# A change to a kernel

A Trainium2 kernel in Tile. Each change is traced through the code before it is run; then its result is given, and at the end why.

## The inputs

From the reference program:

~~~python
D_MODEL = 1024
BATCH = 1
SEQ = 1024
DEPTH = 2
N_MIXERS = 4
N_PER_MIXER = tuple((DEPTH - m + N_MIXERS - 1) // N_MIXERS for m in range(N_MIXERS))
PLE_DIM = 256
ROPE_THETA = 10000.0
EPS = 1e-6
Q_BLOCK = 128
D_FF = (-((-8 * D_MODEL) // 3) + 255) // 256 * 256
GLA_HEADS = 4
GLA_DK = D_MODEL // 2
GLA_DV = D_MODEL
GLA_HK = GLA_DK // GLA_HEADS
GLA_HV = GLA_DV // GLA_HEADS
GLA_RANK = 16
GLA_TAU = 16.0
GLA_CHUNK = 64
GLA_IN = 2 * GLA_DK + 2 * GLA_DV + 2 * GLA_RANK
DIFF_HEAD_DIM = 64
DIFF_HEADS = D_MODEL // (2 * DIFF_HEAD_DIM)
DIFF_IN = 3 * D_MODEL
SSD_D_INNER = 2 * D_MODEL
SSD_HEAD_DIM = 64
SSD_HEADS = SSD_D_INNER // SSD_HEAD_DIM
SSD_GROUPS = 8
SSD_STATE = 128
SSD_CONV = 5
SSD_CHUNK = 128
SSD_CONV_DIM = SSD_D_INNER + 2 * SSD_GROUPS * SSD_STATE
SSD_IN = SSD_D_INNER + SSD_CONV_DIM + 2 * SSD_HEADS
DIL_PAIRS = ((128, 1), (512, 4), (2048, 16))
DIL_GROUPS = len(DIL_PAIRS)
DIL_HEADS = 16
DIL_HEAD_DIM = 64
DIL_IN = 3 * DIL_GROUPS * DIL_WIDTH
~~~

The reference program's inputs, by name, type and shape:

~~~text
x: float32 [1, 1024, 1024]
p: float32 [2, 1, 1024, 256]
norm_mix: float32 [2, 1024]
norm_ffn: float32 [2, 1024]
ffn_w_in: float32 [2, 1024, 5632]
ffn_w_out: float32 [2, 2816, 1024]
ple_norm: float32 [2, 1024]
ple_w_gate: float32 [2, 1024, 1024]
ple_w_proj: float32 [2, 256, 1024]
gla_w_in: float32 [1, 1024, 3104]
gla_w_gate_f: float32 [1, 16, 512]
gla_b_gate_f: float32 [1, 512]
gla_w_gate_b: float32 [1, 16, 512]
gla_b_gate_b: float32 [1, 512]
gla_g_out: float32 [1, 256]
gla_w_out: float32 [1, 1024, 1024]
diff_w_in: float32 [1, 1024, 3072]
diff_g_q: float32 [1, 2, 64]
diff_g_k: float32 [1, 2, 64]
diff_lam_q1: float32 [1, 64]
diff_lam_k1: float32 [1, 64]
diff_lam_q2: float32 [1, 64]
diff_lam_k2: float32 [1, 64]
diff_g_sub: float32 [1, 128]
diff_w_out: float32 [1, 1024, 1024]
ssd_w_in: float32 [0, 1024, 6208]
ssd_conv_w: float32 [0, 5, 4096]
ssd_conv_b: float32 [0, 4096]
ssd_dt_bias_f: float32 [0, 32]
ssd_a_log_f: float32 [0, 32]
ssd_dt_bias_b: float32 [0, 32]
ssd_a_log_b: float32 [0, 32]
ssd_d: float32 [0, 32]
ssd_g_norm: float32 [0, 2048]
ssd_w_out: float32 [0, 2048, 1024]
dil_w_in: float32 [0, 1024, 9216]
dil_g_q: float32 [0, 3, 64]
dil_g_k: float32 [0, 3, 64]
dil_w_out: float32 [0, 1024, 1024]
~~~

## The kernel

This version passes the check below. Parts that the changes do not touch are left out, as marked.

~~~python
import itertools
import math
from contextlib import ExitStack
import concourse.bass as bass
import concourse.tile as tile
from concourse import mybir
from concourse._compat import with_exitstack
F32 = mybir.dt.float32
F32R = mybir.dt.float32r
U32 = mybir.dt.uint32
AF = mybir.ActivationFunctionType
ALU = mybir.AluOpType
AX = mybir.AxisListType
PSUM = bass.MemoryType.PSUM
DRAM = bass.MemoryType.DRAM
P = 128
S = 1024
D = 1024
KT = D // P
NT = S // P
DFF = 2816
NJ = DFF // P
NG = NJ // 2
EPS = 1e-6
GH = 4
GDV = 256
CH = 64
NC = S // CH
TAU = 16.0
Q_SCALE = 128 ** -0.5
PACE = 3.1
DH = 8
LAMBDA_INIT = 0.8 - 0.6 * math.exp(-0.3)
ATT_SCALE = 64 ** -0.5
ALL = slice(None)
def f32(ap):
    return ap.bitcast(F32)
def sl(i, n=P):
    return slice(i * n, (i + 1) * n)
def both(pair, *idx):
    return pair[0][idx], pair[1][idx]
@with_exitstack
# ... lines 43 to 52 left out
):
# ... lines 54 to 56 left out
    const = ctx.enter_context(tc.tile_pool(name="const", bufs=1))
    praw = ctx.enter_context(tc.tile_pool(name="praw", bufs=4))
    pw = ctx.enter_context(tc.tile_pool(name="pw", bufs=6))
    ph = ctx.enter_context(tc.tile_pool(name="ph", bufs=8))
    tiny = ctx.enter_context(tc.tile_pool(name="tiny", bufs=4))
    psA = ctx.enter_context(tc.tile_pool(name="psA", bufs=2, space=PSUM))
    psB = ctx.enter_context(tc.tile_pool(name="psB", bufs=4, space=PSUM))
    dram = ctx.enter_context(tc.tile_pool(name="dram", bufs=1, space=DRAM))
    ident = const.tile([P, P], F32, name="ident")
    nc.sync.dma_start(ident, c_ident)
    identr = const.tile([P, P], F32R, name="identr")
    nc.vector.tensor_copy(identr, ident)
    mhalf = const.tile([P, 8], F32, name="mhalf")
    nc.vector.memset(mhalf, -0.5)
    def ptA(name):
        return psA.tile([P, 2, 512], F32, tag="A", name=name)
    def ptB(name):
        return psB.tile([P, 512], F32, tag="B", name=name)
    def ht(name, shape=None):
        return ph.tile([P] + (shape or [D]), F32, tag="h", name=name)
    def rawt(name, shape=None):
        return praw.tile([P] + (shape or [D]), F32, tag="raw", name=name)
    def open_pool(name, side="left"):
        return tc.alloc_tile_pool(name=name, bufs=1, side=side, reuse_waits="tile")
    def hi_lo(src, hi, lo, lo_eng=None):
        nc.scalar.copy(hi, src)
        (lo_eng or nc.vector).tensor_tensor(lo, src, f32(hi), ALU.subtract)
    def load_w(fill, shape, name, pool=None, tag="w", bufs=6, lo_eng=None):
        raw = rawt(name + "_raw", shape)
        for dst, src in fill(raw):
            nc.sync.dma_start(dst, src)
        hi = (pool or pw).tile([P] + shape, F32R, tag=tag, name=name + "_hi", bufs=bufs)
        lo = (pool or pw).tile([P] + shape, F32R, tag=tag, name=name + "_lo", bufs=bufs)
        hi_lo(raw, hi, lo, lo_eng or nc.gpsimd)
        return hi, lo
    def w_cols(w, k0, nk, c0, ncol):
        return w[k0 * P:(k0 + nk) * P, c0:c0 + ncol].rearrange("(k p) f -> p k f", p=P)
    def load_cols(w, k0, nk, c0, ncol, name):
        return load_w(lambda r: [(r, w_cols(w, k0, nk, c0, ncol))], [nk, ncol], name)
    def mm3(ps, lhs, rhs, start, stop):
        (lh, ll), (rh, rl) = lhs, rhs
        nc.tensor.matmul(ps, lh, rl, start=start, stop=False)
        nc.tensor.matmul(ps, ll, rh, start=False, stop=False)
        nc.tensor.matmul(ps, lh, rh, start=False, stop=stop)
    def rstd_of(ss, n, scale, name):
        r = tiny.tile([P, n], F32, tag=f"rstd{n}", name=name)
        nc.gpsimd.tensor_scalar(r, ss, scale, EPS, ALU.mult, ALU.add)
        nc.gpsimd.tensor_tensor(r, r, mhalf[:, :n], op=ALU.pow)
        return r
    def load_g(row, name):
        g = const.tile([P, D], F32, tag="grow", name=name)
        nc.sync.dma_start(g, row.partition_broadcast(P))
        return g
    def transpose_t(xn, hi, lo, name):
        for j in range(2):
            ps = ptB(f"{name}_tp{j}").rearrange("p (k t) -> p k t", t=P)
            for i in range(4):
                nc.tensor.transpose(ps[:, i, :], xn[:, sl(j * 4 + i)], ident)
            hi_lo(ps, hi[:, sl(j, 4), :], lo[:, sl(j, 4), :])
    def norm_t(h, g, hilo, name):
        xn = rawt(name + "_xn")
        ss = tiny.tile([P, 1], F32, tag="ss", name=name + "_ss")
        nc.scalar.activation(xn, h, AF.Square, accum_out=ss)
        r = rstd_of(ss, 1, 1.0 / D, name + "_r")
        nc.vector.scalar_tensor_tensor(xn, h, r, g, ALU.mult, ALU.mult)
        transpose_t(xn, hilo[0], hilo[1], name)
    def half_tiles(pool, half, name):
        return tuple(pool.tile([P, KT, 512], F32R, tag=f"x{half}{i}", name=f"{name}{half}{i}") for i in range(2))
    def hx_t(hx, t):
        return both(hx[t // 4], ALL, ALL, sl(t % 4))
    def hx_kt(hx, k, t):
        return both(hx[t // 4], ALL, k, sl(t % 4))
    def hx_k(hx, k, half):
        return both(hx[half], ALL, k)
    def dump(i, h):
        if dbg is not None:
            for t in range(NT):
                nc.sync.dma_start(dbg[i, sl(t), :], h[t])
    def gla(hx, hx_pool, norm_half):
        w_in, w_out = gla_w_in[0], gla_w_out[0]
        pool = open_pool("gla")
        mf = pool.tile([P, P], F32, name="mf")
        nc.sync.dma_start(mf, c_mask)
        reset = pool.tile([P, 512], F32, name="reset")
        nc.vector.memset(reset, 1.0)
        nc.vector.memset(reset.rearrange("p (c i) -> p c i", i=P)[:, :, 0:1], 0.0)
        scores = pool.tile([P, NT, P], F32, name="scores")
        ob = pool.tile([P, NT, GDV], F32, name="ob")
        wg = pool.tile([64, 512], F32, name="wg")
# ... lines 146 to 148 left out
        bg = const.tile([P, 2, GH], F32, name="bg")
        nc.sync.dma_start(bg[:, 0, :], gla_b_gate_f[0].rearrange("(h p) -> p h", p=P))
        nc.sync.dma_start(bg[:, 1, :], gla_b_gate_b[0].rearrange("(h p) -> p h", p=P))
        gout = pool.tile([P, GDV], F32, name="gout")
        nc.sync.dma_start(gout, gla_g_out[0].partition_broadcast(P))
        rs = const.tile([P, GH, NT], F32, name="rs")
        o_dram = dram.tile([S, D], F32, name="o_dram")
        r_dram = dram.tile([S, D], F32, name="r_dram")
        zT = pool.tile([64, S], F32, name="zT")
# ... lines 158 to 161 left out
        wz = tuple(pw.tile([P, KT, 64], F32R, tag="w", name=f"wz{i}") for i in range(2))
        hi_lo(zraw, wz[0], wz[1], nc.gpsimd)
        for half in range(2):
# ... lines 165 to 170 left out
        class W:
            def __init__(self, c0, ncol, name):
                self.c0, self.ncol, self.name = c0, ncol, name
                self.nk = 1024 // ncol
                self.raw, self.pair = {}, {}
            def load(self):
                for i in range(KT // self.nk):
                    self.raw[i] = rawt(f"{self.name}_raw{i}", [self.nk, self.ncol])
                    nc.sync.dma_start(self.raw[i], w_cols(w_in, i * self.nk, self.nk, self.c0, self.ncol))
            def split(self, i):
                pair = tuple(pw.tile([P, self.nk, self.ncol], F32R, tag="w", name=f"{self.name}_{i}{j}") for j in range(2))
                raw = self.raw.pop(i)
                nc.scalar.copy(pair[0], raw)
                for c in (sl(0, self.nk // 2), sl(1, self.nk // 2)):
                    nc.gpsimd.tensor_tensor(pair[1][:, c], raw[:, c], f32(pair[0][:, c]), ALU.subtract)
                self.pair[i] = pair
            def parts(self):
                return range(KT // self.nk)
            def at(self, k):
                return both(self.pair[k // self.nk], ALL, k % self.nk)
        def trans_proj(w, dst, key, nm):
            t = ht(nm + "T", [2, 512])
            dst[key] = t.rearrange("p a b -> p (a b)")
            ps = ptA(nm + "ps")
            for half in range(2):
                for k in range(KT):
                    mm3(ps[:, half, :], w.at(k), hx_k(hx, k, half), k == 0, k == KT - 1)
                    yield 0.65
            nc.scalar.copy(t, ps)
        def tok_proj(w, emit, nm):
            for g in range(NT - 2, -1, -2):
                ps = ptA(nm + f"ps{g}").rearrange("p a (b f) -> p (a b) f", f=GDV)
                for i in (1, 0):
                    for k in range(KT):
                        mm3(ps[:, i, :], hx_kt(hx, k, g + i), w.at(k), k == 0, k == KT - 1)
                        if k % 2:
                            yield 0.65
                emit(g, ps[:, 0:2, :])
        def v_out(h):
            def emit(t, ps):
                v = pool.tile([P, 2, GDV], F32, tag="v", name=f"v{h}_{t}", bufs=7)
                nc.scalar.copy(v, ps)
                vt[h, t], vt[h, t + 1] = v[:, 0, :], v[:, 1, :]
            return emit
        def r_out(h):
            def emit(t, ps):
                r = pool.tile([P, 2, GDV], F32, tag="r", name=f"r{h}_{t}", bufs=2)
                nc.scalar.copy(r, ps)
                nc.sync.dma_start(r_dram[t * P:(t + 2) * P, sl(h, GDV)].rearrange("(b p) f -> p b f", p=P), r)
            return emit
# ... lines 221 to 248 left out
        def gates(h, d):
            B = ht(f"B{h}_{d}")
# ... lines 251 to 279 left out
            m = pool.tile([P, 3, NT], F32, tag="mid", name=f"mid{h}_{d}", bufs=4)
# ... lines 281 to 288 left out
        st = {}
        cur = {}
        def prep(h, d, t):
# ... lines 292 to 294 left out
            ex = pool.tile([P, 2, P], F32, tag="ex", name="ex" + nm, bufs=2)
# ... lines 296 to 299 left out
            qk = tuple(pool.tile([P, 2, P], F32R, tag=f"qk{i}", name=f"qk{i}{nm}", bufs=3) for i in range(2))
            hi_lo(ex, qk[0], qk[1])
            vv = tuple(pool.tile([P, GDV], F32R, tag=f"vv{i}", name=f"vv{i}{nm}", bufs=2) for i in range(2))
            st["x", h, d, t] = (ex, qk, vv)
        def score(h, d, t):
# ... lines 305 to 308 left out
            ku = tuple(pool.tile([P, P], F32R, tag=f"ku{i}", name=f"ku{i}{nm}", bufs=2) for i in range(2))
# ... lines 310 to 316 left out
            else:
                nc.vector.copy_predicated(scores[:, t, :], mf.bitcast(U32), sp[:, :P])
                pT = tuple(pool.tile([P, P], F32R, tag=f"p{i}", name=f"p{i}{nm}", bufs=2) for i in range(2))
                hi_lo(scores[:, t, :], pT[0], pT[1])
                st["p", h, d, t] = pT
        def update(h, d, t, last):
# ... lines 323 to 331 left out
            w = pool.tile([P, GDV], F32, tag="wst", name="wst" + nm, bufs=2)
# ... lines 333 to 337 left out
            s2 = tuple(pool.tile([P, GDV], F32R, tag=f"s{i}", name=f"s{i}{nm}", bufs=2) for i in range(2))
# ... lines 339 to 341 left out
        def output(h, d, t):
# ... lines 343 to 355 left out
            o = pool.tile([P, GDV], F32, tag="o", name="o" + nm, bufs=2)
# ... lines 357 to 362 left out
            nc.sync.dma_start(o_dram[sl(t), sl(h, GDV)], o)
        def run(gen):
            for _ in gen:
                pass
# ... lines 367 to 374 left out
        def pump(amount):
            nonlocal due
            due += amount
            while due > 0:
                c = next(filler, None)
                if c is None:
                    return
                due -= c
        E = mybir.EngineType
# ... lines 384 to 422 left out
        def gate_t(t):
            o, r = rawt(f"go{t}o", [GH, GDV]), rawt(f"go{t}r", [GH, GDV])
            nc.sync.dma_start(o.rearrange("p a b -> p (a b)"), o_dram[sl(t), :])
            nc.sync.dma_start(r.rearrange("p a b -> p (a b)"), r_dram[sl(t), :])
            nc.scalar.activation(r, r, AF.Silu)
            for h in range(GH):
                nc.vector.scalar_tensor_tensor(o[:, h, :], o[:, h, :], rs[:, h, t:t + 1], r[:, h, :], ALU.mult, ALU.mult)
            return o.rearrange("p a b -> p (a b)")
        return hs, out_tiles(hs, wo, gate_t, "go"), pool
    def out_tiles(hs, wo, source, nm):
        src, pair = {}, {}
        for i in range(NT + 2):
            if i < NT:
                src[i] = source(i)
            if 1 <= i <= NT:
                pair[i - 1] = tuple(pw.tile([P, KT, P], F32R, tag="w", name=f"{nm}t{i}{j}") for j in range(2))
# ... lines 439 to 448 left out
    def ffn(layer, hs, hx, hx_pool):
        w_in, w_out = ffn_w_in[layer], ffn_w_out[layer]
        left = open_pool(f"ffn{layer}")
        acts, wos = {}, {}
        def in_proj(j):
            nm = f"f{layer}_{j}"
            ws = [load_cols(w_in, 0, KT, c + j * P, P, f"{nm}w{i}") for i, c in enumerate((0, DFF))]
            pair = tuple(left.tile([P, S], F32R, tag="act", name=f"{nm}a{i}", bufs=6) for i in range(2))
            wos[j] = load_w(lambda r: [(r, w_out[sl(j), :])], [D], nm + "o", left, "wo", 4)
            sil = left.tile([P, 2, 512], F32, tag="sil", name=nm + "sil", bufs=2)
            pss = []
            for w in ws:
                ps = ptA(nm + "ps")
                for half in range(2):
                    for k in range(KT):
                        mm3(ps[:, half, :], both(w, ALL, k), hx_k(hx, k, half), k == 0, k == KT - 1)
                pss.append(ps)
            for half in range(2):
                nc.scalar.activation(sil[:, half, :], pss[0][:, half, :], AF.Silu)
                nc.vector.tensor_tensor(sil[:, half, :], sil[:, half, :], pss[1][:, half, :], ALU.mult)
                hi_lo(sil[:, half, :], pair[0][:, sl(half, 512)], pair[1][:, sl(half, 512)])
            acts[j] = pair
        def out_tile(g, t):
            for n in range(2):
                ps = ptB(f"f{layer}o{g}_{t}_{n}")
                cs = sl(n, 512)
                for i, j in enumerate((2 * g, 2 * g + 1)):
                    mm3(ps, both(acts[j], ALL, sl(t)), both(wos[j], ALL, cs), i == 0, i == 1)
                nc.vector.tensor_tensor(hs[t][:, cs], hs[t][:, cs], ps, ALU.add)
        for j in range(NJ):
            in_proj(j)
            if j >= 2 and j % 2 == 0:
                for t in range(NT):
                    out_tile(j // 2 - 1, t)
        hx_pool.release()
        def tiles():
            for t in range(NT):
                out_tile(NG - 1, t)
                yield t
        return tiles(), left
    def ple_weights(layer):
        right = open_pool(f"plew{layer}", "right")
        wgt = [load_w(lambda r, k=k: [(r, ple_w_gate[layer][sl(k), :])], [D], f"pg{layer}{k}", right, f"pg{k}", 2)
               for k in range(KT)]
        wpr = [load_w(lambda r, k=k: [(r, ple_w_proj[layer][sl(k), :])], [D], f"pp{layer}{k}") for k in range(2)]
        return right, wgt, wpr
    def ple_norm_t(layer, h, g, t, scr):
        nm = f"pn{layer}{t}"
        pair = tuple(scr.tile([P, KT, P], F32R, tag=f"pn{i}", name=f"{nm}{i}", bufs=2) for i in range(2))
        norm_t(h, g, pair, nm)
        pt = scr.tile([P, 256], F32, tag="pt", name=nm + "pt", bufs=2)
        nc.sync.dma_start(pt, p[layer, 0][sl(t), :])
        ps = ptB(nm + "pps")
        for i in range(2):
            nc.tensor.transpose(ps[:, sl(i)], pt[:, sl(i)], ident)
        pp = tuple(scr.tile([P, 256], F32R, tag=f"pp{i}", name=f"{nm}pp{i}", bufs=2) for i in range(2))
        hi_lo(ps[:, 0:256], pp[0], pp[1])
        return pair, pp
    def ple_t(layer, h, t, normed, wgt, wpr, scr):
        nm = f"pl{layer}{t}"
        pair, pp = normed
        sig = scr.tile([P, 2, 512], F32, tag="sig", name=nm + "sig")
        ps = ptA(nm + "g")
        for n in range(2):
            for k in range(KT):
                mm3(ps[:, n, :], both(pair, ALL, k), both(wgt[k], ALL, sl(n, 512)), k == 0, k == KT - 1)
            nc.scalar.activation(sig[:, n, :], ps[:, n, :], AF.Sigmoid)
        for n in range(2):
            pps = ptB(f"{nm}p{n}")
            for k in range(2):
                mm3(pps, both(pp, ALL, sl(k)), both(wpr[k], ALL, sl(n, 512)), k == 0, k == 1)
            nc.vector.tensor_tensor(sig[:, n, :], sig[:, n, :], pps, ALU.mult)
            nc.vector.tensor_tensor(h[:, sl(n, 512)], h[:, sl(n, 512)], sig[:, n, :], ALU.add)
    def diff(hx, close_hx, h_dram):
        w_in, w_out = diff_w_in[0], diff_w_out[0]
        pool = open_pool("diff")
        o_dram = dram.tile([S, D], F32, name="od_dram")
        gqk = pool.tile([P, 256], F32, name="gqk")
        nc.sync.dma_start(gqk[:, 0:128], diff_g_q[0].rearrange("a b -> (a b)").partition_broadcast(P))
        nc.sync.dma_start(gqk[:, 128:256], diff_g_k[0].rearrange("a b -> (a b)").partition_broadcast(P))
        nc.vector.tensor_scalar(gqk[:, 0:128], gqk[:, 0:128], ATT_SCALE, None, ALU.mult)
        gsub = pool.tile([P, P], F32, name="gsub")
        nc.sync.dma_start(gsub, diff_g_sub[0].partition_broadcast(P))
        nc.vector.tensor_scalar(gsub, gsub, 1.0 - LAMBDA_INIT, None, ALU.mult)
        lam = rawt("lam", [6, 64])
        for i, a in enumerate((diff_lam_q1, diff_lam_q2, diff_lam_k1, diff_lam_k2)):
            nc.sync.dma_start(lam[:, i, :], a[0].partition_broadcast(P))
        nc.vector.tensor_tensor(lam[:, 4:6, :], lam[:, 0:2, :], lam[:, 2:4, :], ALU.mult)
        ls = const.tile([P, 2], F32, name="ls")
        nc.vector.tensor_reduce(ls, lam[:, 4:6, :], AX.X, ALU.add)
        nc.scalar.activation(ls, ls, AF.Exp)
        neglam = const.tile([P, 1], F32, name="neglam")
        nc.vector.tensor_tensor(neglam, ls[:, 1:2], ls[:, 0:1], ALU.subtract)
        nc.vector.tensor_scalar(neglam, neglam, -LAMBDA_INIT, None, ALU.add)
        N = DH * NT
        wq, wv, kst, qs, vs, st = {}, {}, {}, {}, {}, {}
        raws = {}
        g4 = lambda z: z.rearrange("p (g d) -> p g d", d=64)
        sw = lambda z: z.rearrange("p (g s d) -> p g s d", s=2, d=32)
        def load_raw(hh, i):
            if hh >= DH:
                return
            if i < 2:
                r = rawt(f"dqk{hh}{i}_raw", [4, 256])
                nc.sync.dma_start(r[:, :, 0:P], w_cols(w_in, 4 * i, 4, hh * P, P))
                nc.sync.dma_start(r[:, :, P:256], w_cols(w_in, 4 * i, 4, D + hh * P, P))
            else:
                r = rawt(f"dv{hh}_raw", [KT, P])
                nc.sync.dma_start(r, w_cols(w_in, 0, KT, 2 * D + hh * P, P))
            raws[hh, i] = r
        def split_hi(hh, i):
            if hh >= DH:
                return
            shape = [KT, P] if i == 2 else [4, 256]
            src, tag = (ph, "h") if i == 0 and hh % 2 == 0 else (pw, "w")
            pair = tuple(src.tile([P] + shape, F32R, tag=tag, name=f"dw{hh}{i}{j}") for j in range(2))
            wq[hh, i] = pair
            nc.scalar.copy(pair[0], raws[hh, i])
        def split_lo(hh, i, eng, part=None):
            if hh >= DH:
                return
            pair, raw = wq[hh, i], raws[hh, i]
            c = ALL if part is None else sl(part, raw.shape[1] // 2)
            eng.tensor_tensor(pair[1][:, c], raw[:, c], f32(pair[0][:, c]), ALU.subtract)
        def att_s(i):
            h, t = divmod(i, NT)
            pss = []
            for c in range(2):
                ps = ptA(f"da{h}_{t}s{c}")
                for n in range(2):
                    for s in range(2):
                        nc.tensor.matmul(ps[:, n, :], qs[i][:, c, :], kst[h][:, 2 * c + s, sl(n, 512)],
                                         start=s == 0, stop=s == 1)
                pss.append(ps)
            mx = tiny.tile([P, 2], F32, tag="mx", name=f"da{i}mx")
            l = tiny.tile([P, 2], F32, tag="l", name=f"da{i}l")
            st["s", i] = (pss, mx, l, [])
        def att_max(i):
            pss, mx, l, es = st["s", i]
            for c in range(2):
                nc.vector.tensor_reduce(mx[:, c:c + 1], pss[c], AX.XY, ALU.max, negate=True)
        def att_exp(i, c):
            pss, mx, l, es = st["s", i]
            e = ph.tile([P, 2, 512], F32, tag="h", name=f"da{i}e{c}")
            nc.scalar.activation(e, pss[c], AF.Exp, bias=mx[:, c:c + 1], accum_out=l[:, c:c + 1])
            es.append(e)
        def att_coef(i):
            pss, mx, l, es = st["s", i]
            r = tiny.tile([P, 2], F32, tag="rl", name=f"da{i}r")
            nc.vector.reciprocal(r, l)
            cf = tiny.tile([P, 1], F32, tag="cf", name=f"da{i}cf")
            nc.vector.scalar_tensor_tensor(cf, l[:, 0:1], neglam, r[:, 1:2], ALU.mult, ALU.mult)
            st["c", i] = (r, cf)
        def att_d(i):
            es = st.pop(("s", i))[3]
            r, cf = st.pop(("c", i))
            nc.vector.scalar_tensor_tensor(es[0], es[1], cf, es[0], ALU.mult, ALU.add)
            st["d", i] = (es[0].rearrange("p a b -> p (a b)"), r)
        def att_t(i):
            e, r = st.pop(("d", i))
            pss = []
            for j in range(2):
                ps = ptB(f"da{i // NT}_{i % NT}_tp{j}").rearrange("p (k t) -> p k t", t=P)
                for k in range(4):
                    nc.tensor.transpose(ps[:, k, :], e[:, sl(j * 4 + k)], ident)
                pss.append(ps)
            dt = tuple(ph.tile([P, KT, P], F32R, tag="h", name=f"da{i}dt{j}") for j in range(2))
            st["t", i] = (pss, dt, r)
        def att_hi(i, j):
            pss, dt, r = st["t", i]
            nc.scalar.copy(dt[0][:, sl(j, 4), :], pss[j])
        def att_lo(i, j):
            pss, dt, r = st["t", i]
            nc.vector.tensor_tensor(dt[1][:, sl(j, 4), :], pss[j], f32(dt[0][:, sl(j, 4), :]), ALU.subtract)
        def att_v(i):
            h, t = divmod(i, NT)
            pss, (dh, dl), r = st.pop(("t", i))
            v = [vs[h * NT + k] for k in range(KT)]
            av = ptB(f"da{h}_{t}av")
            for k in range(KT):
                nc.tensor.matmul(av[:, 0:256], dh[:, k, :], v[k], start=k == 0, stop=k == KT - 1)
                if k < KT - 1:
                    nc.tensor.matmul(av[:, 0:P], dl[:, k, :], v[k][:, 0, :], start=False, stop=False)
                if k == KT - 2:
                    nc.tensor.matmul(av[:, 0:P], dl[:, k + 1, :], v[k + 1][:, 0, :], start=False, stop=False)
            st["v", i] = (av, r)
        def att_o(i):
            av, r = st.pop(("v", i))
            o = pool.tile([P, P], F32, tag="o", name=f"da{i}o", bufs=2)
            nc.scalar.activation(o, av[:, 0:P], AF.Copy, scale=r[:, 0:1])
            nc.vector.scalar_tensor_tensor(o, av[:, P:256], r[:, 0:1], o, ALU.mult, ALU.add)
            ss = tiny.tile([P, 1], F32, tag="ss", name=f"da{i}ss")
            nc.scalar.activation(av[:, 384:512], o, AF.Square, accum_out=ss)
            st["o", i] = (o, rstd_of(ss, 1, 1.0 / P, f"da{i}rr"))
        def att_out(i):
            h, t = divmod(i, NT)
            o, rr = st.pop(("o", i))
            nc.vector.scalar_tensor_tensor(o, o, rr, gsub, ALU.mult, ALU.mult)
            nc.sync.dma_start(o_dram[sl(t), sl(h)], o)
        def pr_mm(u):
            h, t = divmod(u, NT)
            ps = ptB(f"dp{h}_{t}")
            for k in range(KT):
                mm3(ps[:, 0:256], hx_kt(hx, k, t), both(wq[h, k // 4], ALL, k % 4), k == 0, k == KT - 1)
            for k in range(KT):
                mm3(ps[:, 256:384], hx_kt(hx, k, t), both(wq[h, 2], ALL, k), k == 0, k == KT - 1)
            tmp = rawt(f"dp{u}tmp", [4, 256])
            rope = pool.tile([P, 2, 64], F32, tag="rope", name=f"rope{u}", bufs=2)
            nc.sync.dma_start(rope, c_rope[t])
            vs[u] = pool.tile([P, 2, P], F32R, tag="v", name=f"dv{u}", bufs=17)
            st["p", u] = (ps, tmp, rope)
        def pr_sq(u):
            ps, tmp, rope = st["p", u]
            nc.scalar.activation(tmp[:, 0, :], ps[:, 0:256], AF.Square)
        def pr_r(u):
            ps, tmp, rope = st["p", u]
            ss = tiny.tile([P, 4], F32, tag="ss4", name=f"dp{u}ss")
            nc.vector.tensor_reduce(ss, g4(tmp[:, 0, :]), AX.X, ALU.add)
            st["r", u] = rstd_of(ss, 4, 1.0 / 64, f"dp{u}r")
        def pr_vhi(u):
            nc.scalar.copy(vs[u][:, 0, :], st["p", u][0][:, 256:384])
        def pr_n(u):
            ps, tmp, rope = st["p", u]
            r = st.pop(("r", u))
            nc.vector.tensor_tensor(g4(tmp[:, 1, :]), g4(ps[:, 0:256]), r.unsqueeze(2).broadcast_to([P, 4, 64]), ALU.mult)
            nc.vector.tensor_tensor(vs[u][:, 1, :], ps[:, 256:384], f32(vs[u][:, 0, :]), ALU.subtract)
        def pr_rope(u):
            ps, tmp, rope = st["p", u]
            qk, a, b = tmp[:, 1, :], tmp[:, 2, :], tmp[:, 3, :]
            nc.gpsimd.tensor_tensor(qk, qk, gqk, ALU.mult)
            nc.gpsimd.tensor_tensor(g4(a), g4(qk), rope[:, 0:1, :].broadcast_to([P, 4, 64]), ALU.mult)
            for s in range(2):
                nc.gpsimd.tensor_tensor(sw(b)[:, :, s, :], sw(qk)[:, :, 1 - s, :],
                                        rope[:, 1:2, sl(s, 32)].broadcast_to([P, 4, 32]), ALU.mult)
        def pr_add(u):
            tmp = st["p", u][1]
            nc.vector.tensor_tensor(tmp[:, 2, :], tmp[:, 2, :], tmp[:, 3, :], ALU.add)
        def pr_hl(u):
            a = st.pop(("p", u))[1][:, 2, :]
            hl = pool.tile([P, 4, 192], F32R, tag="hl", name=f"hl{u}", bufs=1)
            nc.scalar.copy(hl[:, :, 0:64], g4(a))
            nc.gpsimd.tensor_tensor(hl[:, :, 64:128], g4(a), f32(hl[:, :, 0:64]), ALU.subtract)
            nc.gpsimd.tensor_copy(hl[:, 2:4, 128:192], f32(hl[:, 2:4, 0:64]))
            st["hl", u] = hl
        def pr_t(u):
            h, t = divmod(u, NT)
            hl = st.pop(("hl", u))
            if t == 0:
                kst[h] = pool.tile([P, 4, S], F32R, tag="kst", name=f"kst{h}", bufs=2)
            tp = ptB(f"dp{h}_{t}tk").bitcast(F32R).rearrange("p (c t) -> p c t", t=P)
            for c in range(2):
                for s in range(2):
                    nc.tensor.transpose(tp[:, 2 * c + s, :], hl[:, 2 + c, s * 64:s * 64 + P], identr)
            nc.scalar.copy(kst[h][:, :, sl(t)], f32(tp))
            tp = ptB(f"dp{h}_{t}tq").bitcast(F32R).rearrange("p (c t) -> p c t", t=P)
            for c in range(2):
                nc.tensor.transpose(tp[:, c, :], hl[:, c, 0:P], identr)
            qs[u] = pool.tile([P, 2, P], F32R, tag="q", name=f"dq{u}", bufs=9)
            nc.scalar.copy(qs[u], f32(tp[:, 0:2, :]))
        def step(i):
            cur, pa, ppa = (0 <= j < N for j in (i, i - 1, i - 2))
            u, pu = i + 9, i + 8
            has_u, has_pu = u < N, 0 <= pu < N
            hh, ut = divmod(u, NT)
            if has_u and ut == 2:
                load_raw(hh + 1, 0)
            if has_u and ut == 5:
                load_raw(hh + 1, 1)
            if has_u and ut == 6:
                load_raw(hh + 1, 2)
            if cur:
                att_s(i)
            if ppa:
                att_o(i - 2)
            if cur:
                att_max(i)
            if pa:
                att_t(i - 1)
                att_hi(i - 1, 0)
            if cur:
                att_exp(i, 0)
            if has_pu:
                pr_add(pu)
                pr_hl(pu)
            if pa:
                att_lo(i - 1, 0)
                att_hi(i - 1, 1)
            if cur:
                att_exp(i, 1)
            if pa:
                att_lo(i - 1, 1)
            if ppa:
                att_out(i - 2)
            if has_u:
                pr_mm(u)
            if cur:
                att_coef(i)
            if has_u:
                pr_sq(u)
                pr_r(u)
            if cur:
                att_d(i)
            if has_u:
                pr_vhi(u)
                pr_n(u)
                pr_rope(u)
            if has_pu:
                pr_t(pu)
            if pa:
                att_v(i - 1)
            if has_u and ut == 5:
                split_hi(hh + 1, 0)
                split_lo(hh + 1, 0, nc.gpsimd, 0)
            if has_u and ut == 6:
                split_lo(hh + 1, 0, nc.gpsimd, 1)
            if has_u and ut == 7:
                split_hi(hh + 1, 1)
                split_lo(hh + 1, 1, nc.vector)
                split_hi(hh + 1, 2)
                split_lo(hh + 1, 2, nc.gpsimd)
        for j in range(3):
            load_raw(0, j)
            split_hi(0, j)
            split_lo(0, j, nc.gpsimd)
        E = mybir.EngineType
        with tc.manual_schedule(engines={E.PE, E.DVE, E.Activation, E.Pool}):
            for i in range(-9, N + 2):
                step(i)
        close_hx[1]()
        pool.release()
        close_hx[0]()
        pool = open_pool("diffo")
        wo = [load_w(lambda r, k=k: [(r, w_out[sl(k), :])], [D], f"dwo{k}", pool, f"wo{k}", 2,
                     nc.vector if k % 2 else nc.gpsimd) for k in range(KT)]
        hs = []
        for t in range(NT):
            h = ht(f"h2_{t}")
            nc.sync.dma_start(h, h_dram[sl(t), :])
            hs.append(h)
        def load_o(t):
            o = rawt(f"do{t}")
            nc.sync.dma_start(o, o_dram[sl(t), :])
            return o
        return hs, out_tiles(hs, wo, load_o, "do"), pool
    hx_pool = open_pool("hxg", "right")
    hx = [half_tiles(hx_pool, i, "hxg") for i in range(2)]
    g = load_g(norm_mix[0], "gm0")
    xs = []
    for t in range(NT):
        xt = ht(f"x{t}")
        nc.sync.dma_start(xt, x[sl(t), :])
        xs.append(xt)
    def norm_half(half):
        for t in range(4 * half, 4 * half + 4):
            norm_t(xs[t], g, hx_t(hx, t), f"nx{t}")
    hs, tiles, left = gla(hx, hx_pool, norm_half)
    h_dram = dram.tile([S, D], F32, name="h_dram")
    for layer in range(2):
        hx_pool = open_pool(f"hxf{layer}", "right")
        hx = [half_tiles(hx_pool, i, f"hxf{layer}") for i in range(2)]
        g = load_g(norm_ffn[layer], f"gf{layer}")
        for t in tiles:
            norm_t(hs[t], g, hx_t(hx, t), f"nf{layer}{t}")
        dump(3 * layer, hs)
        left.release()
        tiles, left = ffn(layer, hs, hx, hx_pool)
        g = load_g(ple_norm[layer], f"gp{layer}")
        wright, wgt, wpr = ple_weights(layer)
        for t in tiles:
            pass
        dump(3 * layer + 1, hs)
        left.release()
# ... lines 821 to 824 left out
        if layer == 0:
            g2 = scr.tile([P, D], F32, name="g2")
            nc.sync.dma_start(g2, norm_mix[1].partition_broadcast(P))
        normed = {}
        for t in range(NT + 1):
            if t < NT:
                normed[t] = ple_norm_t(layer, hs[t], g, t, scr)
            if t >= 1:
                u = t - 1
                ple_t(layer, hs[u], u, normed[u], wgt, wpr, scr)
                dst = h_dram if layer == 0 else out
                nc.sync.dma_start(dst[sl(u), :], hs[u])
                if layer == 0 and u < 4:
                    norm_t(hs[u], g2, both(hx0, ALL, ALL, sl(u)), f"nd{u}")
        dump(3 * layer + 2, hs)
# ... lines 840 to 849 left out
_INS = ['x', 'p', 'norm_mix', 'norm_ffn', 'ffn_w_in', 'ffn_w_out', 'ple_norm', 'ple_w_gate', 'ple_w_proj',
# ... lines 851 to 853 left out
_OUTS = [((1, 1024, 1024), 'float32')]
# ... lines 855 to 861 left out
    rope = np.stack([np.concatenate([cos, cos], 1), np.concatenate([-sin, sin], 1)], 1)
    rope = rope.reshape(NT, P, 2, 64)
# ... lines 864 to 868 left out
def kernel(**inputs):
# ... lines 870 to 878 left out
    for name, a in given.items():
        arrays[f"in_{name}_dram"] = a
        args.append(nc.dram_tensor(f"in_{name}_dram", a.shape, _mybir.dt.from_np(a.dtype), kind="ExternalInput").ap())
    for i, (shape, dtype) in enumerate(_OUTS):
        dt = _mybir.dt.from_np(_np.dtype(dtype))
        args.append(nc.dram_tensor(f"out_{i}_dram", shape, dt, kind="ExternalOutput").ap())
# ... lines 885 to 889 left out
~~~

## The check

Each version is built for the chip and then run in the instruction-level simulator with its race detector on. The run must end, and the outputs must be finite and agree with the reference within bounds. A version can fail by a data race, a semaphore race, a deadlock, NaN or inf, wrong values, a read of memory that it has not written, or a refusal by the build. The simulator fills memory that was never written with NaN and refuses most reads of bytes that still belong to an earlier tile. Tile gives a tile its slot at its first write; tiles of one tag take their slots in the order in which the code first writes them, while other ready work may be reordered; a deadlock over slots is found when the kernel is built.

## Change 1, to the kernel above

~~~diff
--- before.py
+++ after.py
@@ -523,11 +523,11 @@
         w_in, w_out = diff_w_in[0], diff_w_out[0]
         pool = open_pool("diff")
         o_dram = dram.tile([S, D], F32, name="od_dram")
-        gqk = pool.tile([P, 256], F32, name="gqk")
+        gd = const.tile([P, D], F32, tag="grow", name="gd")
+        gqk, gsub = gd[:, 0:256], gd[:, 256:384]
         nc.sync.dma_start(gqk[:, 0:128], diff_g_q[0].rearrange("a b -> (a b)").partition_broadcast(P))
         nc.sync.dma_start(gqk[:, 128:256], diff_g_k[0].rearrange("a b -> (a b)").partition_broadcast(P))
         nc.vector.tensor_scalar(gqk[:, 0:128], gqk[:, 0:128], ATT_SCALE, None, ALU.mult)
-        gsub = pool.tile([P, P], F32, name="gsub")
         nc.sync.dma_start(gsub, diff_g_sub[0].partition_broadcast(P))
         nc.vector.tensor_scalar(gsub, gsub, 1.0 - LAMBDA_INIT, None, ALU.mult)
         lam = rawt("lam", [6, 64])
@@ -543,33 +543,67 @@
         N = DH * NT
         wq, wv, kst, qs, vs, st = {}, {}, {}, {}, {}, {}
         raws = {}
+        v_dram = dram.tile([S, D], F32, name="v_dram")
         g4 = lambda z: z.rearrange("p (g d) -> p g d", d=64)
         sw = lambda z: z.rearrange("p (g s d) -> p g s d", s=2, d=32)
+        def v_load(b):
+            if b >= 4:
+                return
+            for i in range(2):
+                raws["v", b, i] = r = rawt(f"dwv{b}{i}_raw", [4, 256])
+                nc.sync.dma_start(r, w_cols(w_in, 4 * i, 4, 2 * D + b * 256, 256))
+        def v_split(b, i):
+            if b >= 4:
+                return
+            raw = raws.pop(("v", b, i))
+            wv[b, i] = tuple(ht(f"dwv{b}{i}{j}", [4, 256]) for j in range(2))
+            hi, lo = (w.bitcast(F32R) for w in wv[b, i])
+            nc.scalar.copy(hi, raw)
+            nc.gpsimd.tensor_tensor(lo, raw, f32(hi), ALU.subtract)
+        def values():
+            for b in range(4):
+                for half in range(2):
+                    ps = ptA(f"dv{b}{half}").rearrange("p a (b f) -> p (a b) f", f=256)
+                    for i in range(4):
+                        for k in range(KT):
+                            w = tuple(w.bitcast(F32R)[:, k % 4] for w in wv[b, k // 4])
+                            mm3(ps[:, i, :], hx_kt(hx, k, 4 * half + i), w, k == 0, k == KT - 1)
+                        if half == 0 and i == 0:
+                            v_load(b + 1)
+                        if half == 0 and i > 1:
+                            v_split(b + 1, i - 2)
+                        if i < 3:
+                            yield
+                    v = pw.tile([P, 4, 256], F32, tag="w", name=f"dvo{b}{half}")
+                    nc.scalar.copy(v, ps)
+                    nc.sync.dma_start(v_dram[half * 512:(half + 1) * 512, sl(b, 256)]
+                                      .rearrange("(k p) f -> p k f", p=P), v)
+                    yield
+        def load_v(h):
+            if h < DH:
+                raws["h", h] = r = rawt(f"dv{h}_raw", [NT, P])
+                nc.sync.dma_start(r, v_dram[:, sl(h)].rearrange("(k p) f -> p k f", p=P))
+        def split_v(h):
+            if h < DH:
+                raw = raws.pop(("h", h))
+                vs[h] = tuple(pw.tile([P, NT, P], F32R, tag="w", name=f"dv{h}{j}") for j in range(2))
+                hi_lo(raw, vs[h][0], vs[h][1], nc.gpsimd)
         def load_raw(hh, i):
-            if hh >= DH:
-                return
-            if i < 2:
-                r = rawt(f"dqk{hh}{i}_raw", [4, 256])
+            if hh < DH:
+                raws[hh, i] = r = rawt(f"dqk{hh}{i}_raw", [4, 256])
                 nc.sync.dma_start(r[:, :, 0:P], w_cols(w_in, 4 * i, 4, hh * P, P))
                 nc.sync.dma_start(r[:, :, P:256], w_cols(w_in, 4 * i, 4, D + hh * P, P))
-            else:
-                r = rawt(f"dv{hh}_raw", [KT, P])
-                nc.sync.dma_start(r, w_cols(w_in, 0, KT, 2 * D + hh * P, P))
-            raws[hh, i] = r
         def split_hi(hh, i):
-            if hh >= DH:
-                return
-            shape = [KT, P] if i == 2 else [4, 256]
-            src, tag = (ph, "h") if i == 0 and hh % 2 == 0 else (pw, "w")
-            pair = tuple(src.tile([P] + shape, F32R, tag=tag, name=f"dw{hh}{i}{j}") for j in range(2))
-            wq[hh, i] = pair
-            nc.scalar.copy(pair[0], raws[hh, i])
+            if hh < DH:
+                src, tag = (ph, "h") if hh % 2 else (pw, "w")
+                pair = tuple(src.tile([P, 4, 256], F32R, tag=tag, name=f"dw{hh}{i}{j}") for j in range(2))
+                wq[hh, i] = pair
+                nc.scalar.copy(pair[0], raws[hh, i])
         def split_lo(hh, i, eng, part=None):
-            if hh >= DH:
-                return
-            pair, raw = wq[hh, i], raws[hh, i]
-            c = ALL if part is None else sl(part, raw.shape[1] // 2)
-            eng.tensor_tensor(pair[1][:, c], raw[:, c], f32(pair[0][:, c]), ALU.subtract)
+            if hh < DH:
+                pair, raw = wq[hh, i], raws[hh, i]
+                c = ALL if part is None else sl(part, 2)
+                eng.tensor_tensor(pair[1][:, c], raw[:, c], f32(pair[0][:, c]), ALU.subtract)
         def att_s(i):
             h, t = divmod(i, NT)
             pss = []
@@ -594,7 +628,7 @@
             es.append(e)
         def att_coef(i):
             pss, mx, l, es = st["s", i]
-            r = tiny.tile([P, 2], F32, tag="rl", name=f"da{i}r")
+            r = tiny.tile([P, 2], F32, tag="rl", name=f"da{i}r", bufs=6)
             nc.vector.reciprocal(r, l)
             cf = tiny.tile([P, 1], F32, tag="cf", name=f"da{i}cf")
             nc.vector.scalar_tensor_tensor(cf, l[:, 0:1], neglam, r[:, 1:2], ALU.mult, ALU.mult)
@@ -603,59 +637,66 @@
             es = st.pop(("s", i))[3]
             r, cf = st.pop(("c", i))
             nc.vector.scalar_tensor_tensor(es[0], es[1], cf, es[0], ALU.mult, ALU.add)
-            st["d", i] = (es[0].rearrange("p a b -> p (a b)"), r)
+            st["d", i] = es[0].rearrange("p a b -> p (a b)")
+            st["l", i] = r
         def att_t(i):
-            e, r = st.pop(("d", i))
+            e = st.pop(("d", i))
             pss = []
             for j in range(2):
                 ps = ptB(f"da{i // NT}_{i % NT}_tp{j}").rearrange("p (k t) -> p k t", t=P)
                 for k in range(4):
                     nc.tensor.transpose(ps[:, k, :], e[:, sl(j * 4 + k)], ident)
                 pss.append(ps)
-            dt = tuple(ph.tile([P, KT, P], F32R, tag="h", name=f"da{i}dt{j}") for j in range(2))
-            st["t", i] = (pss, dt, r)
+            if i % 2 == 0:
+                st["dt"] = tuple(pool.tile([P, KT, 2, P], F32R, tag=f"dt{j}", name=f"da{i}dt{j}") for j in range(2))
+            st["t", i] = (pss, st["dt"])
         def att_hi(i, j):
-            pss, dt, r = st["t", i]
-            nc.scalar.copy(dt[0][:, sl(j, 4), :], pss[j])
+            pss, dt = st["t", i]
+            nc.scalar.copy(dt[0][:, sl(j, 4), i % 2, :], pss[j])
         def att_lo(i, j):
-            pss, dt, r = st["t", i]
-            nc.vector.tensor_tensor(dt[1][:, sl(j, 4), :], pss[j], f32(dt[0][:, sl(j, 4), :]), ALU.subtract)
+            pss, dt = st["t", i]
+            nc.vector.tensor_tensor(dt[1][:, sl(j, 4), i % 2, :], pss[j], f32(dt[0][:, sl(j, 4), i % 2, :]), ALU.subtract)
         def att_v(i):
-            h, t = divmod(i, NT)
-            pss, (dh, dl), r = st.pop(("t", i))
-            v = [vs[h * NT + k] for k in range(KT)]
-            av = ptB(f"da{h}_{t}av")
+            h = i // NT
+            st.pop(("t", i - 1))
+            dt = st.pop(("t", i))[1]
+            av = ptB(f"da{h}_{i % NT}av")
             for k in range(KT):
-                nc.tensor.matmul(av[:, 0:256], dh[:, k, :], v[k], start=k == 0, stop=k == KT - 1)
-                if k < KT - 1:
-                    nc.tensor.matmul(av[:, 0:P], dl[:, k, :], v[k][:, 0, :], start=False, stop=False)
-                if k == KT - 2:
-                    nc.tensor.matmul(av[:, 0:P], dl[:, k + 1, :], v[k + 1][:, 0, :], start=False, stop=False)
-            st["v", i] = (av, r)
-        def att_o(i):
-            av, r = st.pop(("v", i))
-            o = pool.tile([P, P], F32, tag="o", name=f"da{i}o", bufs=2)
-            nc.scalar.activation(o, av[:, 0:P], AF.Copy, scale=r[:, 0:1])
-            nc.vector.scalar_tensor_tensor(o, av[:, P:256], r[:, 0:1], o, ALU.mult, ALU.add)
-            ss = tiny.tile([P, 1], F32, tag="ss", name=f"da{i}ss")
-            nc.scalar.activation(av[:, 384:512], o, AF.Square, accum_out=ss)
-            st["o", i] = (o, rstd_of(ss, 1, 1.0 / P, f"da{i}rr"))
+                mm3(av[:, 0:256], both(vs[h], ALL, k), tuple(z[:, k].rearrange("p a t -> p (a t)") for z in dt),
+                    k == 0, k == KT - 1)
+            st["v", i] = av
+        def att_oc(i):
+            oT = pool.tile([P, 256], F32, tag="oT", name=f"da{i}oT")
+            nc.scalar.copy(oT, st.pop(("v", i))[:, 0:256])
+            st["oT", i] = oT
+        def att_ot(i):
+            oT = st.pop(("oT", i))
+            ps = ptB(f"da{i // NT}_{i % NT}_ob").rearrange("p (a t) -> p a t", t=P)
+            for j in range(2):
+                nc.tensor.transpose(ps[:, j, :], oT[:, sl(j)], ident)
+            ss = tiny.tile([P, 2], F32, tag="ss2", name=f"da{i}ss")
+            for j in range(2):
+                nc.scalar.activation(ps[:, 2 + j, :], ps[:, j, :], AF.Square, scale=st["l", i - 1 + j][:, 0:1],
+                                     accum_out=ss[:, j:j + 1])
+            rr = rstd_of(ss, 2, 1.0 / P, f"da{i}rr")
+            for j in range(2):
+                nc.gpsimd.tensor_tensor(rr[:, j:j + 1], rr[:, j:j + 1], st.pop(("l", i - 1 + j))[:, 0:1], ALU.mult)
+            st["o", i] = (ps, rr)
         def att_out(i):
             h, t = divmod(i, NT)
-            o, rr = st.pop(("o", i))
-            nc.vector.scalar_tensor_tensor(o, o, rr, gsub, ALU.mult, ALU.mult)
-            nc.sync.dma_start(o_dram[sl(t), sl(h)], o)
+            ps, rr = st.pop(("o", i))
+            o = pool.tile([P, 2, P], F32, tag="o", name=f"da{i}o", bufs=1)
+            for j in range(2):
+                nc.vector.scalar_tensor_tensor(o[:, j, :], ps[:, j, :], rr[:, j:j + 1], gsub, ALU.mult, ALU.mult)
+            nc.sync.dma_start(o_dram[(t - 1) * P:(t + 1) * P, sl(h)].rearrange("(j p) f -> p j f", p=P), o)
         def pr_mm(u):
             h, t = divmod(u, NT)
             ps = ptB(f"dp{h}_{t}")
             for k in range(KT):
                 mm3(ps[:, 0:256], hx_kt(hx, k, t), both(wq[h, k // 4], ALL, k % 4), k == 0, k == KT - 1)
-            for k in range(KT):
-                mm3(ps[:, 256:384], hx_kt(hx, k, t), both(wq[h, 2], ALL, k), k == 0, k == KT - 1)
             tmp = rawt(f"dp{u}tmp", [4, 256])
             rope = pool.tile([P, 2, 64], F32, tag="rope", name=f"rope{u}", bufs=2)
             nc.sync.dma_start(rope, c_rope[t])
-            vs[u] = pool.tile([P, 2, P], F32R, tag="v", name=f"dv{u}", bufs=17)
             st["p", u] = (ps, tmp, rope)
         def pr_sq(u):
             ps, tmp, rope = st["p", u]
@@ -665,13 +706,10 @@
             ss = tiny.tile([P, 4], F32, tag="ss4", name=f"dp{u}ss")
             nc.vector.tensor_reduce(ss, g4(tmp[:, 0, :]), AX.X, ALU.add)
             st["r", u] = rstd_of(ss, 4, 1.0 / 64, f"dp{u}r")
-        def pr_vhi(u):
-            nc.scalar.copy(vs[u][:, 0, :], st["p", u][0][:, 256:384])
         def pr_n(u):
             ps, tmp, rope = st["p", u]
             r = st.pop(("r", u))
             nc.vector.tensor_tensor(g4(tmp[:, 1, :]), g4(ps[:, 0:256]), r.unsqueeze(2).broadcast_to([P, 4, 64]), ALU.mult)
-            nc.vector.tensor_tensor(vs[u][:, 1, :], ps[:, 256:384], f32(vs[u][:, 0, :]), ALU.subtract)
         def pr_rope(u):
             ps, tmp, rope = st["p", u]
             qk, a, b = tmp[:, 1, :], tmp[:, 2, :], tmp[:, 3, :]
@@ -680,46 +718,50 @@
             for s in range(2):
                 nc.gpsimd.tensor_tensor(sw(b)[:, :, s, :], sw(qk)[:, :, 1 - s, :],
                                         rope[:, 1:2, sl(s, 32)].broadcast_to([P, 4, 32]), ALU.mult)
-        def pr_add(u):
-            tmp = st["p", u][1]
-            nc.vector.tensor_tensor(tmp[:, 2, :], tmp[:, 2, :], tmp[:, 3, :], ALU.add)
+            nc.gpsimd.tensor_tensor(a, a, b, ALU.add)
         def pr_hl(u):
             a = st.pop(("p", u))[1][:, 2, :]
-            hl = pool.tile([P, 4, 192], F32R, tag="hl", name=f"hl{u}", bufs=1)
-            nc.scalar.copy(hl[:, :, 0:64], g4(a))
-            nc.gpsimd.tensor_tensor(hl[:, :, 64:128], g4(a), f32(hl[:, :, 0:64]), ALU.subtract)
-            nc.gpsimd.tensor_copy(hl[:, 2:4, 128:192], f32(hl[:, 2:4, 0:64]))
-            st["hl", u] = hl
+            hl = pool.tile([P, 640], F32R, tag="hl", name=f"hl{u}", bufs=2)
+            qq = hl[:, 0:256].rearrange("p (c d) -> p c d", d=128)
+            kk = hl[:, 256:640].rearrange("p (c d) -> p c d", d=192)
+            nc.scalar.copy(qq[:, :, 0:64], g4(a)[:, 0:2, :])
+            nc.scalar.copy(kk[:, :, 0:64], g4(a)[:, 2:4, :])
+            nc.gpsimd.tensor_tensor(qq[:, :, 64:128], g4(a)[:, 0:2, :], f32(qq[:, :, 0:64]), ALU.subtract)
+            nc.gpsimd.tensor_tensor(kk[:, :, 64:128], g4(a)[:, 2:4, :], f32(kk[:, :, 0:64]), ALU.subtract)
+            nc.scalar.copy(kk[:, :, 128:192], g4(a)[:, 2:4, :])
+            st["hl", u] = (qq, kk)
         def pr_t(u):
             h, t = divmod(u, NT)
-            hl = st.pop(("hl", u))
+            qq, kk = st.pop(("hl", u))
             if t == 0:
                 kst[h] = pool.tile([P, 4, S], F32R, tag="kst", name=f"kst{h}", bufs=2)
             tp = ptB(f"dp{h}_{t}tk").bitcast(F32R).rearrange("p (c t) -> p c t", t=P)
             for c in range(2):
                 for s in range(2):
-                    nc.tensor.transpose(tp[:, 2 * c + s, :], hl[:, 2 + c, s * 64:s * 64 + P], identr)
+                    nc.tensor.transpose(tp[:, 2 * c + s, :], kk[:, c, s * 64:s * 64 + P], identr)
             nc.scalar.copy(kst[h][:, :, sl(t)], f32(tp))
             tp = ptB(f"dp{h}_{t}tq").bitcast(F32R).rearrange("p (c t) -> p c t", t=P)
             for c in range(2):
-                nc.tensor.transpose(tp[:, c, :], hl[:, c, 0:P], identr)
+                nc.tensor.transpose(tp[:, c, :], qq[:, c, :], identr)
             qs[u] = pool.tile([P, 2, P], F32R, tag="q", name=f"dq{u}", bufs=9)
             nc.scalar.copy(qs[u], f32(tp[:, 0:2, :]))
         def step(i):
-            cur, pa, ppa = (0 <= j < N for j in (i, i - 1, i - 2))
-            u, pu = i + 9, i + 8
-            has_u, has_pu = u < N, 0 <= pu < N
+            cur, pa = (0 <= j < N for j in (i, i - 1))
+            av = pa and i % 2 == 0
+            ov = 0 <= i - 2 < N and i % 2 == 1
+            u, pu, pt = i + 10, i + 9, i + 8
+            has_u, has_pu, has_pt = (0 <= j < N for j in (u, pu, pt))
             hh, ut = divmod(u, NT)
             if has_u and ut == 2:
                 load_raw(hh + 1, 0)
-            if has_u and ut == 5:
+            if has_u and ut == 4:
                 load_raw(hh + 1, 1)
-            if has_u and ut == 6:
-                load_raw(hh + 1, 2)
+            if i >= -1 and i % NT == NT - 1:
+                load_v((i + 1) // NT)
             if cur:
                 att_s(i)
-            if ppa:
-                att_o(i - 2)
+            if ov:
+                att_oc(i - 2)
             if cur:
                 att_max(i)
             if pa:
@@ -728,7 +770,6 @@
             if cur:
                 att_exp(i, 0)
             if has_pu:
-                pr_add(pu)
                 pr_hl(pu)
             if pa:
                 att_lo(i - 1, 0)
@@ -737,10 +778,10 @@
                 att_exp(i, 1)
             if pa:
                 att_lo(i - 1, 1)
-            if ppa:
-                att_out(i - 2)
             if has_u:
                 pr_mm(u)
+            if ov:
+                att_ot(i - 2)
             if cur:
                 att_coef(i)
             if has_u:
@@ -749,30 +790,44 @@
             if cur:
                 att_d(i)
             if has_u:
-                pr_vhi(u)
                 pr_n(u)
                 pr_rope(u)
-            if has_pu:
-                pr_t(pu)
-            if pa:
+            if has_pt:
+                pr_t(pt)
+            if ov:
+                att_out(i - 2)
+            if av:
                 att_v(i - 1)
+            if i >= 0 and i % NT == 0:
+                split_v(i // NT)
             if has_u and ut == 5:
                 split_hi(hh + 1, 0)
                 split_lo(hh + 1, 0, nc.gpsimd, 0)
             if has_u and ut == 6:
                 split_lo(hh + 1, 0, nc.gpsimd, 1)
+                split_hi(hh + 1, 1)
+                split_lo(hh + 1, 1, nc.vector, 0)
             if has_u and ut == 7:
-                split_hi(hh + 1, 1)
-                split_lo(hh + 1, 1, nc.vector)
-                split_hi(hh + 1, 2)
-                split_lo(hh + 1, 2, nc.gpsimd)
-        for j in range(3):
+                split_lo(hh + 1, 1, nc.vector, 1)
+        v_load(0)
+        for j in range(2):
+            v_split(0, j)
+        for j in range(2):
             load_raw(0, j)
-            split_hi(0, j)
-            split_lo(0, j, nc.gpsimd)
         E = mybir.EngineType
         with tc.manual_schedule(engines={E.PE, E.DVE, E.Activation, E.Pool}):
-            for i in range(-9, N + 2):
+            gen = values()
+            for j in range(2):
+                next(gen)
+                split_hi(0, j)
+                split_lo(0, j, nc.vector)
+            for i in range(-10, 0):
+                step(i)
+                for j in range(3):
+                    next(gen, None)
+            for _ in gen:
+                pass
+            for i in range(0, N + 2):
                 step(i)
         close_hx[1]()
         pool.release()
~~~

### Trace

1. The diff in order.
 - `gqk`, `gsub` move into `gd`, a `const` tile of tag "grow".
 - New: `v_dram`, `v_load` (tag "raw"), `v_split` (tag "h"), `values()` (tag "A", tag "w", DRAM), `load_v`/`split_v` ("raw", "w").
 - `load_raw`, `split_hi`, `split_lo` lose the value weights, and odd heads now take tag "h".
 - "rl" gets 6 buffers. `dt` becomes a pair tile in `pool`. `att_v` swaps operands and runs once per two tiles. `att_oc`, `att_ot` and the new `att_out` transpose the result back.
 - `pr_mm` and `pr_n` drop values. The add moves to Pool inside `pr_rope`. `hl` gets a new layout and two buffers.
 - `step` shifts by one (`u = i + 10`). The prologue interleaves `next(gen)` with `step`.

2. Who writes `gd` before it is read? Two DMAs write columns 0:256 and a third writes 256:384. The scalings touch 0:128 and 256:384. Columns 384 onward are never read. The earlier "grow" tile `g` has its last readers in the PLE loop, before `diff`. This one closes.

3. Could a value load see stale DRAM? `values()` writes `v_dram` by DMA, and `load_v(0)` is called at i = -1, when `(i + 1) // NT` is 0. Columns `sl(0)` lie in block b = 0, written at yields 4 and 8, both earlier in the code. Tile orders DRAM tile reads after writes. For h = 7, block 3 is written by the 32nd yield. The count is 4·2·4 = 32 yields, against 2 + 10·3 = 32 calls. Closed.

4. `att_v` operands: stationary `vs[h][:, k]` is [128 keys, 128], moving `z[:, k]` is [128, 2·128]. The output [128, 256] stays within one bank. `att_hi` fills `dt[..., i % 2, :]` for i even and odd before `att_v(i - 1)` at even i. At i = 2, `att_v(1)` uses tiles 0 and 1. At i = 3, `att_oc(1)` reads `("v", 1)` and `("l", 0)`, `("l", 1)` are present. Scaling by 1/l moves into `rr`, while Square uses `scale` 1/l, so o·(1/l)·rstd is preserved. The last is step 64: `av` holds since pa is true for 63, and step 65 has `ov` for 63. Values agree. At step i = 2, `att_hi(1, ·)` precedes `att_v(1)`, and `dt` for i = 2 is first written at step 3. One buffer suffices.

5. Engine legality: Pool handles only SBUF operands in `pr_rope`, `pr_hl` and the `rr` product. ACT writes `ps[:, 2 + j, :]` as fp32 in PSUM, and VectorE takes one PSUM tensor. The transposes into `ps[:, j, :]` only overwrite their columns. Legal.

6. Tag "w" has 6 slots. Even heads hold 4 and `dvo` tiles take the other 2 in the prologue. Later `vs[h]` takes 2. `split_v(h)` follows `att_v(8h - 1)` in the same step, so the old pair is read by then. Closed.

7. Prologue positions, by call number n of `next(gen)`. Two precede the loop; after step -10, n = 5; after -9, 8; after -8, 11; after -7, 14; after -6, 17; after -5, 20. Call 1 + 8b runs `v_load(b + 1)`. Calls 3 + 8b and 4 + 8b run `v_split(b + 1, 0)` and `v_split(b + 1, 1)`.

8. Is tag "raw" (4 slots) enough there? First trip, step -10: `dwv10`, `dwv11` and `tmp0` are live, three. Middle trip: `load_raw(1, 0)` at step -8 (u = 2) makes `dqk10` live. `v_load(2)` at n = 9 gives `dqk10`, `tmp2`, `dwv20`, `dwv21`, four. `v_split(2, 0)` at n = 11 frees one before step -7, and `pr_hl(2)` frees `tmp2` before `pr_sq(3)` writes `tmp3`. That fits.

9. Step -6 (u = 4, `ut == 4`) runs `load_raw(1, 1)`. Live: `dqk10`, `dqk11`, and `tmp4` once `pr_hl(3)` has freed `tmp3`. Call 17 (b = 2) runs `v_load(3)`: `dwv30` takes the fourth slot and `dwv31` queues.

10. Step -5: `pr_hl(4)` reads `tmp4` and frees it, and `dwv31` takes that slot, being ahead in tag order. Then `nc.scalar.activation(tmp[:, 0, :], ps[:, 0:256], AF.Square)` of `pr_sq(5)` is the first write of `tmp5`. Holders: `dqk10`, until `split_lo(1, 0, ..., 1)` at step -4; `dqk11`, until step -3; `dwv30`, until `v_split(3, 0)` at n = 19; `dwv31`, until n = 20. All four releases come after `pr_sq(5)` in the code. `v_split(3, 0)` needs `nc.scalar.copy(hi, raw)` on ACT, behind `pr_sq(5)` in the ACT order fixed by `tc.manual_schedule`. The Pool release of `dqk10` sits behind `pr_rope(5)`, which needs `tmp5` through `pr_n(5)`. Each release waits on the instruction that waits for it, a cycle.

11. Does tag "h" (8 slots) agree independently? At step -5, `split_hi(1, 0)` takes 2 "h" tiles because `hh % 2` is 1. Live then: `wv[2]` 4, `dw10` 2, and `wv[3, 0]` 2 at n = 19, making eight. `wv[3, 1]` at n = 20 needs a `wv[2]` slot, and those are read on PE until n = 24, after step -3. In step -3, `pr_t(5)` transposes `hl(5)`, which ACT writes in step -4, behind the blocked `hi` copy. PE therefore stops before call 24. A second cycle.

12. Can reordering escape? Only if the listed engines were free to reorder, and PE, DVE, Activation and Pool are all named in the manual schedule. The "raw" order `dwv30`, `dwv31`, `tmp5` is fixed as well. The omitted lines do not touch these tags inside this region.

13. Weighing: the dataflow, DRAM ordering and operand rules close. The slot cycle on "raw" at step -5 is met first, with the one on "h" behind it, and neither depends on timing. The forecast is a deadlock over slots, found when the kernel is built. The remaining doubt is how far the manual schedule holds program order.

Verdict before the run: it deadlocks (chance of passing: 10 in 100).

### Result

The version deadlocked.

~~~text
DeadlockException: Deadlock detected!
Tile gf1_20217 (needed by I-20218, InstDMACopy from kernel.py::108) is waiting for a slot of tag 'grow' of pool 'const' (bufs=1); all of that tag's slots are held by gd_11664.
Tile rope7_12739 (needed by I-12740, InstDMACopy from kernel.py::699) is waiting for a slot of tag 'rope' of pool 'diff' (bufs=2); all of that tag's slots are held by rope5_12460, rope6_12604.
Tile dp5tmp_12459 (needed by I-12462, InstActivation from kernel.py::703) is waiting for a slot of tag 'raw' of pool 'praw' (bufs=4); all of that tag's slots are held by dqk10_raw_12009, dqk11_raw_12288, dwv30_raw_12424, dwv31_raw_12426.
Tile dp0_4tk_12618 (needed by I-12619, InstMatmult from kernel.py::741) is waiting for a slot of tag 'B' of pool 'psB' (bufs=4); all of that tag's slots are held by dp0_3tk_12474, dp0_3tq_12480, dp0_5_12434, dp0_6_12578.
If the tiles on a line above must be live at the same time, raise bufs= for their tag or give some of them another tag.
  line 940, in kernel: with _tile.TileContext(nc) as tc:
~~~

## Trying a fix

Step 10 found this fault: the message has `dp5tmp` waiting for "raw", held by `dqk10`, `dqk11`, `dwv30`, `dwv31`. The "grow", "rope" and "B" lines follow from it. Step 11's cycle on "h" is mended too: five calls per step put calls 17 to 24 before step -5.

~~~diff
--- before.py
+++ after.py
@@ -824,5 +824,5 @@
             for i in range(-10, 0):
                 step(i)
-                for j in range(3):
+                for j in range(5):
                     next(gen, None)
             for _ in gen:
~~~

`v_load(3)` now falls after step -8 and its splits after step -7, before `dqk11` is loaded. "raw" peaks at four: `dqk10`, `dwv30`, `dwv31` and one `tmp`, which `pr_hl(2)` hands on. `wv[2]` ends at call 24, before step -5, so "h" holds at most `wv[3]` and `dw1`, eight. Call 32 falls after step -5. The risk left is a fault that the deadlock hid, such as SBUF space or wrong values; the recounted tags favour a pass. Chance of passing: 80 in 100.

The patched version passed the check.

The run confirms that five calls per step let the version build and pass; it was not run on a chip. It does not show the "h" part alone. The patch cures the fault for the check: `dwv30` and `dwv31` release earlier in written order. It gives up the interleaving of value calls with steps -4 to -1. Moving `load_raw(hh + 1, 1)` to `ut == 6` would mend "raw" but leave "h"; untested.

## Why change 1 failed

Under `tc.manual_schedule`, a slot must be freed by work that does not itself wait, through its engine's fixed order or through its data, for the first write of the tile that needs the slot. This comes from the code's order plus the stated rule that tiles of one tag are first written in code order. Before the change no generator shared "raw" here: three weight raws and one `tmp` filled its four slots.

On a chip. The build stops while the instructions are being ordered, so no program exists and nothing reaches a chip.

The trace in hindsight. The forecast was right, and step 10 decided it. The result agrees with step 12's reading: the schedule held program order across this stall.

Step 11's cycle on "h" is not in the message, because Activation stops earlier, so no run shows it. By the code it stands: 4 + 2 + 2 tiles fill eight slots. The patched version does not have it: call 24, which ends the reads of `wv[2]`, falls after step -6, before `split_hi(1, 0)` asks for "h" tiles in step -5.

To carry over. When a prologue interleaves a generator with steps under `tc.manual_schedule`, place each generator call between the numbered steps and count each shared tag's slots there. Check that the last use of some holder does not wait, by engine order or by data, for the waiting tile's first write.
